# A change to a kernel

A Trainium2 kernel in raw Bass. Each change is traced through the code before it is run; then its result is given, and at the end why.

## The inputs

From the reference program:

~~~python
D_MODEL = 1024
BATCH = 1
SEQ = 256
DEPTH = 1
N_ATTN_HEADS = 8
HEAD_DIM = 64
D_ATTN = N_ATTN_HEADS * HEAD_DIM
ROT_DIM = HEAD_DIM // 4
ROPE_THETA = 500000.0
MOBA_BLOCK = 256
MOBA_TOPK = 3
MOBA_Q_CHUNK = 32
N_SSM_HEADS = 16
SSM_HEAD_DIM = 64
D_SSM = N_SSM_HEADS * SSM_HEAD_DIM
SSM_GROUPS = 2
SSM_HEADS_PER_GROUP = N_SSM_HEADS // SSM_GROUPS
D_STATE = 128
CONV_K = 4
SSD_CHUNK = 256
D_CONV = D_SSM + 2 * SSM_GROUPS * D_STATE
DT_MIN = 0.001
DT_MAX = 0.1
D_MIX = D_ATTN + D_SSM
D_IN_PROJ = 3 * D_ATTN + D_SSM + D_CONV + N_SSM_HEADS
SPLIT_POINTS = (D_ATTN, 2 * D_ATTN, 3 * D_ATTN, 3 * D_ATTN + D_SSM, 3 * D_ATTN + D_SSM + D_CONV)
D_FF = 2816
FFN_RESIDUAL_WEIGHT = 0.5
EPS = 1e-6
kernel_name = "hymba_moba_ssd_macaron_layer"
_drawn_inputs = setup_inputs
def setup_inputs(seed: int = 0) -> dict:
    key = jax.random.key(seed)
    ks = jax.random.split(key, 20)
    f32 = jnp.float32
    def normal(k, shape, scale):
        return jax.random.normal(k, shape, f32) * scale
    def gain(k, shape):
        return 1.0 + 0.02 * jax.random.normal(k, shape, f32)
    dt_init = jnp.exp(jax.random.uniform(ks[9], (DEPTH, N_SSM_HEADS), f32,
                                         math.log(DT_MIN), math.log(DT_MAX)))
    return {
        "x": normal(ks[0], (BATCH, SEQ, D_MODEL), 1.0),
        "ffn1_norm": gain(ks[1], (DEPTH, D_MODEL)),
        "ffn1_w1": normal(ks[2], (DEPTH, D_MODEL, D_FF), D_MODEL ** -0.5),
        "ffn1_w3": normal(ks[3], (DEPTH, D_MODEL, D_FF), D_MODEL ** -0.5),
        "ffn1_w2": normal(ks[4], (DEPTH, D_FF, D_MODEL), D_FF ** -0.5),
        "mix_norm": gain(ks[5], (DEPTH, D_MODEL)),
        "w_in": normal(ks[6], (DEPTH, D_MODEL, D_IN_PROJ), D_MODEL ** -0.5),
        "conv_w": normal(ks[7], (DEPTH, CONV_K, D_CONV), CONV_K ** -0.5),
        "conv_b": normal(ks[8], (DEPTH, D_CONV), 0.01),
        "dt_bias": dt_init + jnp.log(-jnp.expm1(-dt_init)),
        "A_log": jnp.log(jax.random.uniform(ks[10], (DEPTH, N_SSM_HEADS), f32, 1.0, 16.0)),
        "D_skip": 1.0 + 0.1 * jax.random.normal(ks[11], (DEPTH, N_SSM_HEADS), f32),
        "attn_out_norm": gain(ks[12], (DEPTH, D_ATTN)),
        "ssd_out_norm": gain(ks[13], (DEPTH, D_SSM)),
        "w_out": normal(ks[14], (DEPTH, D_MIX, D_MODEL), D_MIX ** -0.5),
        "ffn2_norm": gain(ks[15], (DEPTH, D_MODEL)),
        "ffn2_w1": normal(ks[16], (DEPTH, D_MODEL, D_FF), D_MODEL ** -0.5),
        "ffn2_w3": normal(ks[17], (DEPTH, D_MODEL, D_FF), D_MODEL ** -0.5),
        "ffn2_w2": normal(ks[18], (DEPTH, D_FF, D_MODEL), D_FF ** -0.5),
        "final_norm": gain(ks[19], (D_MODEL,)),
    }
def setup_inputs(seed=0):
    import zlib
    import numpy as np
    out = dict(_drawn_inputs(seed))
    spreads = {}
    factors = {'ffn1_norm': 4.797,
     'conv_b': 7.336,
     'attn_out_norm': 6.924,
     'ssd_out_norm': 4.88,
     'ffn2_norm': 8.0,
     'final_norm': 2.846}
    for name, (base, spread) in spreads.items():
        noise = np.random.default_rng([zlib.crc32(name.encode()), seed]).standard_normal(out[name].shape)
        drawn = base * np.exp(spread * noise) if base else spread * noise
        out[name] = jnp.asarray(drawn.astype(out[name].dtype))
    for name, factor in factors.items():
        out[name] = (out[name] * factor).astype(out[name].dtype)
    return out
~~~

## The kernel

This version passes the check below. Parts that the changes do not touch are left out, as marked.

~~~python
from contextlib import ExitStack
import numpy as np
import concourse.bass as bass
from concourse import mybir
P = 128
SEQ, D, F = 256, 1024, 2816
TT = SEQ // P
KD = D // P
HEADS, HD, ROT = 8, 64, 16
D_ATTN = HEADS * HD
SH, SP_, GROUPS = 16, 64, 2
D_SSM = SH * SP_
N_STATE, TAPS = 128, 4
D_CONV = D_SSM + 2 * GROUPS * N_STATE
D_IN = 3 * D_ATTN + D_SSM + D_CONV + SH
D_MIX = D_ATTN + D_SSM
CT = D_CONV // P
EPS = 1e-6
THETA = 500000.0
MASKED = -(2.0 ** 99)
RAW_SLOTS, HALF_SLOTS = 3, 6
HALF = 1024
FT = F // P
FI = FT // 2
PAIRS = FI - 1
MIX_UNIT0 = 3 * FI
CONV_ORDER = (8, 9, 10, 11, 0, 1, 2, 3, 4, 5, 6, 7)
CHUNKS = ("z0", "q", "k", "z1", "v")
M_CHUNK = {"z0": 0, "q": 16, "k": 20, "z1": 24, "v": 28}
M_CONV, M_OUT = 4, 32
CHUNK_COL = {"q": 0, "k": D_ATTN, "v": 2 * D_ATTN, "z0": 3 * D_ATTN, "z1": 3 * D_ATTN + 512}
OUT_ROWS = (4, 5, 6, 7, 8, 9, 10, 11, 0, 1, 2, 3)
# ... lines 33 to 41 stand in the diff
S1, S2, S3, S4 = range(4)
P_BANK = {1: 4, 2: 0, 3: 1, 4: 2, 5: 5, 6: 6, 7: 7}
GU_BANK = 3
C_ID, C_TRI, C_MASK, C_COS, C_SIN, C_SEL, C_AHEAD, C_END = 0, 128, 384, 512, 544, 576, 592, 848
LEAST = -3.0e38
DT_ROWS = 3 * SH
# ... lines 48 to 64 left out
def build(nc, x_in, w1s, w3s, w2s, norms, w_in, conv_w, conv_b, dt_bias, A_log, D_skip,
# ... lines 66 to 68 left out
    with ExitStack() as ctx:
        def sb(name, shape, dtype=f32):
            return ctx.enter_context(nc.sbuf_tensor(name, shape, dtype))
        def sem(name):
            return ctx.enter_context(nc.semaphore(name))
        raw = sb("raw", [P, RAW_SLOTS, 2 * HALF])
        w_hi = sb("w_hi", [P, HALF_SLOTS, HALF], f32r)
        w_lo = sb("w_lo", [P, HALF_SLOTS, HALF], f32r)
# ... lines 77 to 79 left out
        normed = sb("normed", [P, TT, D_MIX])
        norm_w = sb("norm_w", [P, 2, D])
# ... lines 82 to 91 left out
        sumsq = sb("sumsq", [P, 2, 10])
        mean_sq = sb("mean_sq", [P, 10])
# ... lines 94 to 99 stand in the diff
        gu_lo = sb("gu_lo", [P, 2, SEQ], f32r)
        bias_col = sb("bias_col", [DT_ROWS, 1])
        dtT = sb("dtT", [DT_ROWS, SEQ])
        conv_acc = sb("conv_acc", [P, 4, SEQ])
        silu_g = conv_acc[:, 0, :]
        x_tok = sb("x_tok", [P, TT, D_SSM])
        z_silu = sb("z_silu", [P, TT, D_SSM])
# ... lines 107 to 116 left out
        with ExitStack() as mixer:
            xbc, qT, kT = (mixer.enter_context(nc.sbuf_tensor(name, shape, f32)) for name, shape in (
# ... lines 119 to 124 left out
        w2_sum = x_tok[:, :, :].rearrange("p t d -> p (t d)").rearrange("p (b c) -> p b c", b=4)
# ... lines 126 to 133 left out
        bank = ctx.enter_context(nc.psum_tensor("bank", [P, 8, 512], f32))
        G_BANK, U_BANK = 4, 5
        PAIR_T_BANK = 6
# ... lines 137 to 156 left out
        norm_loaded = [sem(f"norm_loaded{n}") for n in range(4)]
# ... lines 158 to 162 left out
        wdt_hi_ready = sem("wdt_hi_ready")
        wdt_ready = sem("wdt_ready")
# ... lines 165 to 170 stand in the diff
        pool_step = sem("pool_step")
        weighed = sem("weighed")
        scaled_left = sem("scaled_left")
        scaled_right = sem("scaled_right")
        scaled = sem("scaled")
# ... lines 176 to 178 left out
        gate_done = sem("gate_done")
        up_done = sem("up_done")
# ... lines 181 to 197 left out
        last_ready = sem("last_ready")
        pair_copied = sem("pair_copied")
# ... lines 200 to 205 stand in the diff
        gu_split = sem("gu_split")
        pair_used = sem("pair_used")
# ... lines 208 to 211 left out
        acc_ready = sem("acc_ready")
# ... lines 213 to 308 left out
        def _(sp):
            def load_x(t, c):
                cols = slice(c * 512, (c + 1) * 512)
# ... lines 312 to 333 left out
            for n in range(2):
                if n == 0:
                    w2_load(0, 0, 0, False)
                else:
                    for kind in range(3):
                        u = MIX_UNITS - 3 + kind
                        sp.wait_ge(half_ready, MIX_HALF0 + 2 * u + 2)
# ... lines 341 to 346 left out
                if n == 0:
                    sp.dma_start(cst[:, P:], consts[:, P:]).then_inc(consts_loaded, 16)
# ... lines 349 to 354 left out
                w2_load(n, FI - 1, 0)
                if n == 0:
                    for u in range(2):
                        sp.wait_ge(half_ready, MIX_HALF0 - 1 + u)
                        mix_load(sp, u)
                if n == 0:
                    sp.wait_ge(last_ready, 2)
                    mix_load(sp, 2)
# ... lines 363 to 369 stand in the diff
            sp.wait_ge(out_stored, 16 * 2 * TT)
        @block.gpsimd
        def _(pool):
            steps = [0]
            def step(ins):
                steps[0] += 1
                ins.then_inc(pool_step, 1)
# ... lines 377 to 405 stand in the diff
                step(pool.tensor_scalar(m, sumsq[:, 0, col:col + 1], 1.0 / 512, EPS, ALU.mult, ALU.add))
                pool.tensor_tensor(rstd[:, col:col + 1], m, minus_half[:, :], ALU.pow).then_inc(rstd_ready, 1)
            def rotate(tok):
                v = tok[:, :, :].rearrange("p t (h d) -> p t h d", h=HEADS)
                for t in range(TT):
# ... lines 411 to 417 left out
                    pool.tensor_tensor(r, r, rot_t[:, t, :, :], ALU.add).then_inc(rotated, 1)
            def softplus():
# ... lines 420 to 427 left out
                step(pool.tensor_tensor(p, p, e, ALU.mult))
                step(pool.tensor_scalar(v, v, 0.0, None, ALU.max))
                step(pool.tensor_tensor(dt, p, v, ALU.add))
                pool.wait_ge(neg_a_ready, 1)
                step(pool.tensor_scalar(w, dt, -1.0, None, ALU.mult))
                pool.tensor_tensor(w, w, dts[:, 3, 0, :].unsqueeze(1).to_broadcast([P, TT, SH]),
                                   ALU.mult).then_inc(a_ready, 1)
            def fold(n):
# ... lines 436 to 441 stand in the diff
                        continue
                    xs = x[:, t, c * 512:(c + 1) * 512]
                    pool.tensor_tensor(xs, w2_sum[:, part, :], xs, ALU.add).then_inc(folded, 1)
            def params_loads():
# ... lines 446 to 450 left out
                pool.dma_start(bias_col[0:SH, :], dt_bias.rearrange("(h a) -> h a", a=1)).then_inc(params_loaded, 16)
# ... lines 452 to 468 stand in the diff
            softplus()
            pool.wait_ge(transposed, 8)
            for t in range(TT):
                for j in range(2):
                    pool.wait_ge(x_tok_ready, 2 * j + t + 1)
                    pool.tensor_tensor(
                        normed[:, t, D_ATTN + j * 512:D_ATTN + (j + 1) * 512].rearrange("p (h d) -> p h d", d=SP_),
                        x_tok[:, t, j * 512:(j + 1) * 512].rearrange("p (h d) -> p h d", d=SP_),
                        skip16[:, 8 * j:8 * j + 8].unsqueeze(2).to_broadcast([P, 8, SP_]), ALU.mult).then_inc(skip_ready, 1)
# ... lines 478 to 481 left out
            rotate(k_tok)
# ... lines 483 to 495 stand in the diff
                act.wait_ge(loaded, count)
                dst = w_hi[:, slot, :]
                act.activation(by_tile(dst) if columns else dst, src, ACT.Copy).then_inc(hi_ready, 1)
            def ffn_hi(n, i, odd, kind):
                _, slot, src = ffn_half(n, i, odd, kind)
                u0 = FFN_UNIT0[n] + kind
                split_hi(slot, src, raw_loaded[u0 % RAW_SLOTS], i * 16 + loads_count(u0), True)
            def rows_hi(odd, kind, low):
                rows_wait(act, odd, kind, low)
                act.activation(rows_part(w_hi[:, ffn_half(0, 0, odd, kind)[1], :], low), rows_src(odd, kind, low),
                               ACT.Copy).then_inc(hi_ready if low else top_hi_ready, 1)
            def first_scale(t, c):
                done, left = (scaled_right, False) if c else (scaled_left, True)
                act.wait_ge(first_weighed, 1 if left else 3)
                act.wait_ge(rstd_ready, t + 1)
                part = normed[:, t, c * 512:(c + 1) * 512]
                act.activation(part, part, ACT.Identity, scale=rstd[:, t:t + 1]).then_inc(done, 1)
# ... lines 513 to 520 stand in the diff
                u = MIX_UNIT0 + m // 2
                split_hi(slot, src, raw_loaded[u % RAW_SLOTS], loads_count(u), by_columns(m))
            def square_x(n, t, c):
                if n:
                    act.wait_ge(x_ready, 4 * (n - 1) + 2 * t + c + 1)
# ... lines 526 to 536 stand in the diff
                r, right = 2 * (n % 2) + t, normed[:, t, 512:1024]
                act.activation(right, right, ACT.Identity, scale=rstd[:, r:r + 1]).then_inc(scaled_right, 1)
            def hT_hi_part(count, bank_n, row, t):
                act.wait_ge(transposed, count)
                act.activation(hT_hi[:, row:row + 4, t * P:(t + 1) * P],
                               bank[:, bank_n, :].rearrange("p (k c) -> p k c", k=4), ACT.Copy).then_inc(hT_hi_ready, 1)
            def norm_hi(n, t):
                for j in range(2):
                    hT_hi_part(hT_count(n) + 2 * t + j + 1, T_BANKS[j], 4 * j, t)
# ... lines 546 to 552 left out
            def sum4_hi(n, i):
# ... lines 554 to 557 left out
                act.activation(w_hi[:, SPLIT_REST[n], 0:512], w2_sum[:, T4, :], ACT.Copy).then_inc(sum4_hi_ready, 1)
            def sums_hi_part(n, i):
# ... lines 560 to 563 left out
                act.activation(sums_hi[:, :, :], w2_sum[:, 0:3, :], ACT.Copy).then_inc(sums_hi_ready, 1)
# ... lines 565 to 610 left out
            def third_pair(n):
# ... lines 612 to 618 left out
                act.wait_ge(gate_done, looped(n, 2, 1) + 1)
# ... lines 620 to 623 left out
            def last_step(n):
                i = FI - 1
# ... lines 626 to 628 left out
                for j in range(2):
                    last_hi(n, j)
# ... lines 631 to 636 stand in the diff
                act.wait_ge(pair_done, 2 * n + t + 1)
                g = bank[:, t, :].rearrange("p (j c) -> p j c", j=2)[:, :, 0:P]
                dst = z_silu[:, t, 0:2 * P].rearrange("p (j c) -> p j c", j=2)
# ... lines 640 to 682 left out
            act.dma_start(norm_row, norms[0].rearrange("(a d) -> a d", a=1)).then_inc(norm_loaded[0], 16)
# ... lines 684 to 695 left out
            for c in range(2):
                act.wait_ge(x_loaded[2 + c], 16)
                square_x(0, 1, c)
# ... lines 699 to 716 stand in the diff
            act.activation(select_r[:, :], cst[:, C_SEL:C_SEL + SH], ACT.Copy).then_inc(consts_r, 1)
            norm_hi(1, 1)
            mix_hi(4)
            mix_hi(5)
# ... lines 721 to 723 left out
            def chunk_out(c, t, func, dst):
# ... lines 725 to 728 left out
                act.activation(dst[:, t, :], bank[:, chunk_bank(c) + t, :], func).then_inc(proj_out, 1)
            def first_tap(j):
# ... lines 731 to 736 left out
                act.activation(conv_acc[:, j % 4, :], bank[:, conv_bank(j), 0:SEQ], ACT.Identity,
                               bias=conv_p[:, TAPS, c:c + 1], scale=conv_p[:, TAPS - 1, c:c + 1]).then_inc(tap_ready, 1)
# ... lines 739 to 745 left out
            def decay_exp(h):
# ... lines 747 to 749 left out
                for s, (a, b) in enumerate(((0, 256), (256, 384))):
                    act.activation(decay[:, h % 2, a:b], bank[:, 4 + h % 2, a:b], ACT.Exp,
                                   bias=dts[:, 7, s, h:h + 1]).then_inc(decay_ready, 1)
            def square_mix(col, first_col, count):
                for t in range(TT):
                    act.wait_ge(gated, count + t + 1)
                    act.activation(conv_acc[:, 2 * t:2 * t + 2, :],
                                   normed[:, t, first_col:first_col + 512].rearrange("p (a b) -> p a b", a=2), ACT.Square,
                                   accum_out=sumsq[:, 0, col + t:col + t + 1]).then_inc(sq_ready, 1)
# ... lines 759 to 763 left out
            def softmax_exp(h):
                act.wait_ge(max_ready, h + 1)
                for t, (a, b) in enumerate(((0, 128), (128, 384))):
                    act.activation(probs[:, h % 2, a:b], probs[:, h % 2, a:b], ACT.Exp,
                                   bias=row_bias[:, h, t:t + 1], scale=HD ** -0.5,
                                   accum_out=row_sum[:, t, h:h + 1]).then_inc(probs_ready, 1)
# ... lines 770 to 854 left out
            square_x(2, 1, 0)
            square_x(2, 1, 1)
            scale_right(2, 1)
            norm_hi(2, 1)
            ffn_steps(1)
# ... lines 860 to 866 stand in the diff
        @block.vector
        def _(dve):
            steps = [0]
            def step(ins):
# ... lines 871 to 873 left out
            def split_lo(half, columns):
                h, slot, src = half
# ... lines 876 to 880 left out
            def ffn_lo(n, i, odd, kind):
                split_lo(ffn_half(n, i, odd, kind), True)
            def mix_lo(m):
                split_lo(mix_half(m), by_columns(m))
            def update_x(n, t, c):
                dve.wait_ge(acc_ready, 4 * (n - 1) + 2 * t + c + 1)
# ... lines 887 to 897 stand in the diff
            def first_weigh(t, c):
                dve.wait_ge(norm_spread, c + 1)
                cols = slice(c * 512, (c + 1) * 512)
                dve.tensor_tensor(normed[:, t, cols], x[:, t, cols], bank[:, 2 + c, :], ALU.mult).then_inc(first_weighed, 1)
            def rows_lo(odd, kind, low):
                slot, order = ffn_half(0, 0, odd, kind)[1], 2 * odd + kind + 1
                dve.wait_ge(hi_ready if low else top_hi_ready, order)
                return dve.tensor_tensor(rows_part(w_lo[:, slot, :], low), rows_src(odd, kind, low),
                                         rows_part(w_hi[:, slot, :].bitcast(f32), low), ALU.subtract)
# ... lines 907 to 913 stand in the diff
                dve.wait_ge(weighed, weighed_count(n, t) - 1)
                dve.wait_ge(rstd_ready, rstd_count(n) + t + 1)
                r, left = 2 * (n % 2) + t, normed[:, t, 0:512]
                dve.tensor_scalar(left, left, rstd[:, r:r + 1], None, ALU.mult).then_inc(scaled_left, 1)
            def norm_half(n, t, c):
                if t == 0:
                    dve.wait_ge(norm_loaded[n], 16)
                dve.wait_ge(rstd_ready, rstd_count(n) + t + 1)
                r, cols = 2 * (n % 2) + t, slice(c * 512, (c + 1) * 512)
# ... lines 923 to 930 left out
            def norm_lo(n, t):
                for j in range(2):
                    hT_lo_part(hT_count(n) + 2 * t + j + 1, T_BANKS[j], 4 * j, t)
# ... lines 934 to 984 left out
            def last_lo(n, j):
                slot = FFN_SLOT[n][j]
                dve.wait_ge(last_hi_ready, 2 * n + j + 1)
                dve.tensor_tensor(in_two(w_lo[:, slot, :]), w2_blocks(n, 0)[:, 2 * j:2 * j + 2, :],
                                  in_two(w_hi[:, slot, :].bitcast(f32)), ALU.subtract).then_inc(last_ready, 1)
            def fold_sums(n):
                dve.wait_ge(fold_copied, n + 1)
                dve.wait_ge(sums_ready, PAIRS * (n + 1))
                dve.wait_ge(last_products, 3 * n + 1)
                dve.scalar_tensor_tensor(w2_sum[:, T1, :], bank[:, P_BANK[6], :], 0.5, w2_sum[:, T4, :],
                                         ALU.mult, ALU.add).then_inc(fold_sum, 1)
                dve.wait_ge(fold_sum, 4 * n + 1)
                dve.wait_ge(last_products, 3 * n + 3)
                dve.scalar_tensor_tensor(w2_sum[:, T3, :], bank[:, P_BANK[7], :], 0.5, w2_sum[:, T1, :],
                                         ALU.mult, ALU.add).then_inc(fold_sum, 1)
# ... lines 1000 to 1009 stand in the diff
                dve.wait_ge(silu_ready, looped(n, i, odd) + 1)
                dve.wait_ge(gu_split, FT * n + 2 * i + odd)
                dve.tensor_tensor(gu[:, odd, :], bank[:, GU_BANK, SEQ:], silu_g, ALU.mult).then_inc(gu_ready, 1)
            def product_lo(n, i, odd, cols=SEQ):
                dve.wait_ge(gu_hi_ready, looped(n, i, odd) + 1)
                dve.tensor_tensor(gu_lo[:, odd, 0:cols], gu[:, odd, 0:cols], gu_hi[:, odd, 0:cols].bitcast(f32),
# ... lines 1016 to 1031 left out
            def third_pair(n):
# ... lines 1033 to 1044 left out
                ffn_lo(n, 3, 1, 1)
                product_lo(n, 2, 1)
            def last_step(n):
                i = FI - 1
                second_lo(n, i - 1, 1)
                up_silu(n, i, 0)
                product_lo(n, i, 0)
                for j in range(2):
# ... lines 1053 to 1058 stand in the diff
            def pair_mul(n, t):
                dve.wait_ge(pair_silu_ready, 2 * n + t + 1)
                gu_tok, s = (v[:, t, 0:2 * P].rearrange("p (j c) -> p j c", j=2) for v in (normed, z_silu))
                u = bank[:, t, :].rearrange("p (j c) -> p j c", j=2)[:, :, P:2 * P]
                dve.tensor_tensor(gu_tok, u, s, ALU.mult).then_inc(pair_gu_ready, 1)
# ... lines 1064 to 1117 left out
            dve.wait_ge(rstd_ready, 1)
            right = slice(512, 1024)
            dve.scalar_tensor_tensor(normed[:, 0, right], x[:, 0, right], rstd[:, 0:1], bank[:, 3, :],
                                     ALU.mult, ALU.mult).then_inc(scaled_right, 1)
# ... lines 1122 to 1133 left out
            dve.wait_ge(rstd_ready, 2)
            left = normed[:, 1, 0:512]
            dve.wait_ge(first_weighed, 2)
# ... lines 1137 to 1157 stand in the diff
                              ALU.subtract).then_inc(wdt_ready, 1)
            mix_lo(4)
            mix_lo(5)
            v, ncs = (dts[:, j, :, :] for j in (0, 7))
            def softplus_argument():
                dve.wait_ge(dt_done, 1)
                step(dve.tensor_copy(v, bank[:, 6, 0:TT * SH].rearrange("p (t h) -> p t h", t=TT)))
                dve.scalar_tensor_tensor(dts[:, 1, :, :], v, -1.0, v, ALU.mult, ALU.min).then_inc(dt_arg, 1)
            def atanh_argument():
# ... lines 1167 to 1170 left out
                dve.tensor_tensor(e, e, p, ALU.mult).then_inc(atanh_arg, 1)
# ... lines 1172 to 1252 left out
            for m in range(5, MIX_HALVES):
# ... lines 1254 to 1297 left out
                if m == 40:
                    for kind in range(2):
                        ffn_lo(1, 0, 0, kind)
            update_x(2, 0, 0)
            update_x(2, 0, 1)
            weigh_x(2, 0, 0)
            weigh_x(2, 0, 1)
            scale_left(2, 0)
# ... lines 1306 to 1313 stand in the diff
            norm_lo(2, 1)
            ffn_steps(1)
            fold_right(1, 0)
            update_x(3, 0, 0)
# ... lines 1318 to 1326 stand in the diff
            def three(dst, lhs, rhs, start, stop):
                pe.matmul(dst, lhs[0], rhs[0], start=start, stop=False, skip_group_check=True)
                pe.matmul(dst, lhs[0], rhs[1], start=False, stop=False, skip_group_check=True)
                return pe.matmul(dst, lhs[1], rhs[0], start=False, stop=stop, skip_group_check=True)
            def hT(k, part):
                return hT_hi[:, k, part], hT_lo[:, k, part]
            def w_cols(slot, k):
                return tuple(w[:, slot, k * P:(k + 1) * P] for w in (w_hi, w_lo))
            def tok(t):
                return slice(t * P, (t + 1) * P)
            def columns_product(slot, dst, part=slice(0, SEQ), tiles=range(KD)):
                for k in tiles:
                    last = three(dst[:, part], w_cols(slot, k), hT(k, part), k == 0, k == KD - 1)
# ... lines 1340 to 1358 left out
            def down_second(n, i):
# ... lines 1360 to 1363 left out
                for j in (6, 5, 7):
                    last = product(n, j, start, stop)
                    if stop:
                        last.then_inc(last_products, 1)
                product(n, 3, start, False).then_inc(second_products, 1)
            def down_last(n):
                pe.wait_ge(last_ready, 2 * n + 2)
# ... lines 1371 to 1382 stand in the diff
                if kind == 0 and not (isinstance(f, int) and f == 0):
                    pe.wait_ge(gu_ready, f)
                columns_product(slot, bank[:, GU_BANK, kind * SEQ:(kind + 1) * SEQ]).then_inc(up_done if kind else gate_done, 1)
# ... lines 1386 to 1395 left out
            def pair_product(n, t, odd):
                s, other = FFN_SLOT[n][2 * odd:2 * odd + 2]
                dst = bank[:, t, odd * 2 * P:(odd + 1) * 2 * P].rearrange("p (w c) -> p w c", w=2)
                for k in range(KD):
# ... lines 1400 to 1405 left out
                    last = three(dst, hT(k, tok(t)), tuple(w[:, s:other + 1:other - s, k * P:(k + 1) * P] for w in (w_hi, w_lo)),
                                 k == 0, k == KD - 1)
                return last
            def pair_transposes(n, t):
                pe.wait_ge(pair_gu_ready, 2 * n + t + 1)
                for j in range(2):
                    a = j * SEQ + t * P
                    last = pe.transpose(bank[:, PAIR_T_BANK, a:a + P], normed[:, t, j * P:(j + 1) * P], ident)
                last.then_inc(pair_T, 1)
            def keep_clock(count, b=U_BANK):
                for _ in range(count):
                    pe.matmul(bank[:, b, 0:P], ident, ident, start=True, stop=True)
# ... lines 1418 to 1475 left out
            def dt_transposes():
                pe.wait_ge(dtT_ready, 1)
                pe.wait_ge(consts_loaded, 16)
                for t in range(TT):
                    last = pe.matmul(bank[:, 6, t * SH:(t + 1) * SH], dtT[:, tok(t)], cst[0:DT_ROWS, C_SEL:C_SEL + SH],
# ... lines 1481 to 1495 left out
            def cumsum_T():
                pe.wait_ge(cs_tok_ready, 2)
                for j, t in enumerate((0, 1, 1)):
                    last = pe.transpose(bank[:, 7, j * P:(j + 1) * P], cs_rows[:, t, :], ident)
                last.then_inc(csT_done, 1)
            def cb_products():
                pe.wait_ge(xbc_ready, 4)
                for g in range(GROUPS):
                    b, c = xbc[:, 8 + g, :], xbc[:, 10 + g, :]
                    pe.matmul(bank[:, 4 + g, 0:SEQ], b[:, 0:P], c, start=True, stop=True)
                    pe.matmul(bank[:, 4 + g, SEQ:SEQ + P], b[:, P:SEQ], c[:, P:SEQ], start=True, stop=True).then_inc(cb_done, 1)
            def x_transposes(j):
# ... lines 1508 to 1512 left out
                for t in range(TT):
                    for k in range(4):
                        last = pe.transpose(bank[:, 6 + t, k * P:(k + 1) * P], xbc[:, 4 * j + k, tok(t)], ident)
                    last.then_inc(xT_done, 1)
            def chunk_part(m, t):
                b, q, slot = chunk_bank(chunk_of(m)), m % 4, mix_half(m)[1]
                for k in range(2):
                    last = three(bank[:, b + t, :], hT(2 * q + k, tok(t)),
                                 tuple(w[:, slot, k * 512:(k + 1) * 512] for w in (w_hi, w_lo)),
                                 q == 0 and k == 0, q == 3 and k == 1)
                return last
            def first_chunk():
                pe.wait_ge(params_loaded, 16 * 6)
# ... lines 1526 to 1536 stand in the diff
                        last = chunk_part(m, t)
                        if t == 1:
                            last.then_inc(half_used, 1)
                        elif m == 3:
                            last.then_inc(z0_first, 1)
# ... lines 1542 to 1604 left out
            def probs_transposes(h):
# ... lines 1606 to 1608 left out
                for a in range(3):
                    last = pe.transpose(bank[:, probs_bank(h), a * P:(a + 1) * P],
# ... lines 1611 to 1621 left out
            def out_part(j, t, c):
                slot = mix_half(M_OUT + j)[1]
                return three(bank[:, 2 * t + c, :], hT(mix_row(OUT_ROWS[j]), tok(t)),
                             tuple(w[:, slot, c * 512:(c + 1) * 512] for w in (w_hi, w_lo)), j == 0, j == 11)
            def out_half(j):
# ... lines 1627 to 1632 left out
                for t in range(TT):
# ... lines 1634 to 1636 left out
                    for c in range(2):
                        last = out_part(j, t, c)
                last.then_inc(half_used, 1)
            def out_attention():
                pe.wait_ge(hT_ready, 14)
                for c in range(2):
                    for j in range(8, 12):
                        if c == 0:
                            pe.wait_ge(half_ready, MIX_HALF0 + M_OUT + j + 1)
                        last = out_part(j, 0, c)
                    last.then_inc(acc_ready, 1)
# ... lines 1648 to 1657 stand in the diff
                if m < M_CONV + CT:
                    conv_half(m - M_CONV)
                elif m < M_OUT:
# ... lines 1661 to 1715 left out
def looped(n, i, odd):
    return (FT - 2) * n + 2 * i + (odd - 2)
# ... lines 1718 to 1721 left out
def sq_count(n, t):
    return (0, 4, 14, 18)[n] + 2 * t
def rstd_count(n):
    return (0, 2, 10, 12)[n]
def hT_count(n):
    return (0, 4, 14)[n]
def chunk_bank(c):
    return {"z0": 0, "q": 2, "k": 0, "z1": 2, "v": 0}[c]
# ... lines 1730 to 1759 left out
~~~

## The check

Each version is built for the chip and then run in the instruction-level simulator with its race detector on. The run must end, and the outputs must be finite and agree with the reference within bounds. A version can fail by a data race, a semaphore race, a deadlock, NaN or inf, wrong values, a read of memory that it has not written, or a refusal by the build. The simulator fills memory that was never written with NaN and refuses most reads of bytes that still belong to an earlier tile. The race detector takes semaphore waits and drains, with what follows from them, as order. Queue order serves between TensorE's matmuls and transposes, except in the row-tile case below; on another engine it does not order a compute instruction's write after an earlier compute instruction's read, whatever the distance. It also counts as data races, when nothing orders them, two engines on one PSUM bank and 32-partition quadrant, reads included; two matmuls from different row tiles of one tiling mode into one bank and quadrant; and two Pool instructions in which different Q7 cores both read or both write the same 16 partitions, the cores being counted from each operand's start partition. A wait on an engine's compute instruction covers its earlier compute instructions. Most reads of SBUF or PSUM bytes last written under another tensor's name are refused, padding included.

## Change 1, to the kernel above

~~~diff
--- before.py
+++ after.py
@@ -33,9 +33,9 @@
 MIX_HALVES = 12 + 4 * len(CHUNKS) + 12
 MIX_UNITS = MIX_HALVES // 2
 MIX_HALF0 = 4 * FI
-MIX_SLOT = (4, 5, 2, 3, 0, 1)
-FFN_SLOT = ((0, 1, 3, 5), (2, 3, 0, 1))
-SPLIT_LEFT, SPLIT_REST = 4, (2, 5)
+MIX_SLOT = (4, 3, 2, 5, 0, 1)
+FFN_SLOT = ((0, 1, 3, 5), (2, 5, 0, 1))
+SPLIT_LEFT, SPLIT_REST = 4, (2, 3)
 FFN_UNIT0 = (0, MIX_UNIT0 + MIX_UNITS)
 FFN_HALF0 = (0, MIX_HALF0 + MIX_HALVES)
 T1, T3, T2, T4 = range(4)
@@ -94,6 +94,8 @@
         rstd = sb("rstd", [P, 10])
         row_mean = sb("row_mean", [P, 4])
         minus_half = sb("minus_half", [P, 1])
+        eps = sb("eps", [P, 1])
+        last_sq = sb("last_sq", [P, 1])
         norm_row = norm_w[0:1, 0, :]
         ones_row = mix_w[0:1, D:D + P]
         gu_hi = sb("gu_hi", [P, 2, SEQ], f32r)
@@ -165,6 +167,7 @@
         x_ready = sem("x_ready")
         sq_ready = sem("sq_ready")
         rstd_ready = sem("rstd_ready")
+        eps_ready = sem("eps_ready")
         left_mean_ready = sem("left_mean_ready")
         mean_ready = sem("mean_ready")
         out_weighed = sem("out_weighed")
@@ -200,6 +203,7 @@
         fold_copied = sem("fold_copied")
         fold_sum = sem("fold_sum")
         folded = sem("folded")
+        left_folded = sem("left_folded")
         silu_ready = sem("silu_ready")
         gu_ready = sem("gu_ready")
         gu_hi_ready = sem("gu_hi_ready")
@@ -363,7 +367,7 @@
                     for u in range(3, MIX_UNITS):
                         sp.wait_ge(half_ready, MIX_HALF0 + 2 * (u - 3) + 2)
                         mix_load(sp, u)
-            for t, c in ((0, 0), (0, 1), (1, 0)):
+            for t, c in ((0, 1), (0, 0), (1, 0)):
                 sp.wait_ge(scaled_right if c else scaled_left, 6 + t + 1)
                 cols = slice(c * 512, (c + 1) * 512)
                 sp.dma_start(out[t * P:(t + 1) * P, cols], normed[:, t, cols]).then_inc(out_stored, 16)
@@ -377,29 +381,18 @@
                 pool.wait_ge(pool_step, steps[0])
             pool.memset(cs_rows[:, :, :], 0.0).then_inc(zeros_ready, 1)
             pool.memset(ones_row, 1.0).then_inc(ones_ready, 1)
+            pool.memset(eps[:, :], EPS).then_inc(eps_ready, 1)
             step(pool.memset(minus_half[:, :], -0.5))
             step(pool.memset(bias_col[:, :], 0.0))
-            def left_mean(n, t):
-                r = 2 * (n % 2) + t
-                pool.wait_ge(sq_ready, sq_count(n, t) + 1)
-                pool.tensor_scalar(mean_sq[:, r:r + 1], sumsq[:, 0, r:r + 1], EPS, None, ALU.add).then_inc(left_mean_ready, 1)
             def mean_power(n, t):
                 r = 2 * (n % 2) + t
                 pool.wait_ge(mean_ready, 2 * n + t + 1)
                 pool.tensor_tensor(rstd[:, r:r + 1], row_mean[:, r:r + 1], minus_half[:, :], ALU.pow).then_inc(rstd_ready, 1)
-            def row_rstd(n, t):
-                left_mean(n, t)
-                mean_power(n, t)
             def weigh_first():
                 left = slice(0, 512)
                 pool.wait_ge(norm_loaded[3], 16)
                 pool.wait_ge(x_ready, 9)
                 pool.tensor_tensor(normed[:, 0, left], x[:, 0, left], norm_w[:, 1, left], ALU.mult).then_inc(out_weighed, 1)
-            def scale_weighed():
-                left = normed[:, 0, 0:512]
-                pool.wait_ge(out_weighed, 1)
-                pool.wait_ge(rstd_ready, rstd_count(3) + 1)
-                pool.tensor_scalar(left, left, rstd[:, 2:3], None, ALU.mult).then_inc(scaled_left, 1)
             def mix_rstd(col, order):
                 pool.wait_ge(sq_ready, order)
                 m = mean_sq[:, col:col + 1]
@@ -436,6 +429,8 @@
                 for j, (t, c, part) in enumerate(((0, 0, T4), (0, 1, T1), (1, 1, T3), (1, 0, T3))):
                     if j == 0:
                         pool.wait_ge(fold_copied, n + 1)
+                    if j == 0 and n == 0:
+                        pool.wait_ge(gu_ready, looped(0, FI - 1, 1) + 1)
                     if j in (1, 2):
                         pool.wait_ge(fold_sum, 4 * n + j)
                     if j == 3 and n == 0:
@@ -452,17 +447,19 @@
                 pool.dma_start(norm_w[:, 1, :], norms[1].partition_broadcast(P)).then_inc(norm_loaded[1], 16)
                 pool.dma_start(mix_w[:, 0:D_ATTN], attn_norm.partition_broadcast(P)).then_inc(mix_w_loaded, 16)
                 pool.dma_start(mix_w[:, D_ATTN:], ssd_norm.partition_broadcast(P)).then_inc(mix_w_loaded, 16)
-            row_rstd(0, 0)
+            pool.wait_ge(sq_ready, 1)
+            pool.tensor_scalar(mean_sq[:, 0:1], sumsq[:, 0, 0:1], EPS, None, ALU.add).then_inc(left_mean_ready, 1)
+            mean_power(0, 0)
             slot = ffn_half(0, 0, 0, 0)[1]
             pool.wait_ge(hi_ready, 1)
             pool.tensor_tensor(rows_part(w_lo[:, slot, :], 1), rows_src(0, 0, 1),
                                rows_part(w_hi[:, slot, :].bitcast(f32), 1), ALU.subtract).then_inc(low_ready, 1)
-            row_rstd(0, 1)
+            mean_power(0, 1)
             pool.wait_ge(first_products, 2)
             params_loads()
             fold(0)
             for t in range(TT):
-                row_rstd(1, t)
+                mean_power(1, t)
             pool.dma_start(norm_w[:, 0, :], norms[2].partition_broadcast(P)).then_inc(norm_loaded[2], 16)
             pool.wait_ge(scaled_right, 4)
             pool.dma_start(norm_w[:, 1, :], norms[3].partition_broadcast(P)).then_inc(norm_loaded[3], 16)
@@ -483,13 +480,11 @@
             for col in range(4, 10):
                 mix_rstd(col, col + 5)
             for t in range(TT):
-                row_rstd(2, t)
+                mean_power(2, t)
             fold(1)
-            left_mean(3, 0)
             weigh_first()
-            mean_power(3, 0)
-            scale_weighed()
-            row_rstd(3, 1)
+            for t in range(TT):
+                mean_power(3, t)
         @block.scalar
         def _(act):
             def split_hi(slot, src, loaded, count, columns):
@@ -513,8 +508,12 @@
             def mix_hi(m):
                 if m == 0:
                     act.wait_ge(first_products, PAIRS)
+                if m == 1:
+                    act.wait_ge(gate_done, looped(0, FI - 1, 1) + 1)
                 if m == 2:
                     act.wait_ge(second_products, PAIRS)
+                if m == 3:
+                    act.wait_ge(up_done, looped(0, FI - 1, 1) + 1)
                 if HALF_SLOTS <= m < MIX_HALVES:
                     act.wait_ge(half_used, m - HALF_SLOTS + 1)
                 _, slot, src = mix_half(m)
@@ -526,11 +525,36 @@
                 cols, r = slice(c * 512, (c + 1) * 512), 2 * (n % 2) + t
                 act.activation(z_silu[:, t, cols], x[:, t, cols], ACT.Square, scale=D ** -0.5,
                                accum_out=sumsq[:, c, r:r + 1]).then_inc(sq_ready, 1)
+                if c == 0 and n + t > 0:
+                    act.wait_ge(eps_ready, 1)
+                    act.wait_ge(sq_ready, sq_count(n, t) + 1)
+                    act.activation(mean_sq[:, r:r + 1], sumsq[:, 0, r:r + 1], ACT.Identity,
+                                   bias=eps[:, :]).then_inc(left_mean_ready, 1)
                 if c == 1:
                     act.wait_ge(sq_ready, sq_count(n, t) + 2)
                     act.wait_ge(left_mean_ready, 2 * n + t + 1)
                     act.activation(row_mean[:, r:r + 1], sumsq[:, 1, r:r + 1], ACT.Identity,
                                    bias=mean_sq[:, r:r + 1]).then_inc(mean_ready, 1)
+            def square_last():
+                for j in range(2):
+                    act.wait_ge(x_ready, 12 + j)
+                    cols = slice(512 + j * SEQ, 512 + (j + 1) * SEQ)
+                    act.activation(z_silu[:, 1, cols], x[:, 1, cols], ACT.Square, scale=D ** -0.5,
+                                   accum_out=last_sq[:, :] if j else sumsq[:, 1, 3:4]).then_inc(sq_ready, 1)
+                    act.wait_ge(sq_ready, sq_count(3, 1) + 2 + j)
+                    if j == 0:
+                        act.wait_ge(left_mean_ready, 8)
+                        act.activation(mean_sq[:, 3:4], sumsq[:, 1, 3:4], ACT.Identity,
+                                       bias=mean_sq[:, 3:4]).then_inc(left_mean_ready, 1)
+                    else:
+                        act.wait_ge(left_mean_ready, 9)
+                        act.activation(row_mean[:, 3:4], last_sq[:, :], ACT.Identity,
+                                       bias=mean_sq[:, 3:4]).then_inc(mean_ready, 1)
+            def scale_out():
+                act.wait_ge(out_weighed, 1)
+                act.wait_ge(rstd_ready, rstd_count(3) + 1)
+                left = normed[:, 0, 0:512]
+                act.activation(left, left, ACT.Identity, scale=rstd[:, 2:3]).then_inc(scaled_left, 1)
             def scale_right(n, t):
                 act.wait_ge(weighed, weighed_count(n, t))
                 act.wait_ge(rstd_ready, rstd_count(n) + t + 1)
@@ -631,6 +655,7 @@
                 fold_copy(n)
                 if n == 0:
                     mix_hi(0)
+                    mix_hi(1)
                 silu(n, i, 1)
                 product_hi(n, i, 1)
             def pair_silu(n, t):
@@ -699,18 +724,17 @@
             first_scale(1, 1)
             norm_hi(0, 1)
             ffn_steps(0)
-            mix_hi(1)
             act.wait_ge(params_loaded, 16 * 6)
             act.activation(wdt_parts[:, :, 0:SH], wdt[:, :, :], ACT.Copy).then_inc(wdt_hi_ready, 1)
             act.activation(wdt_parts[:, :, SH:2 * SH], wdt[:, :, :], ACT.Copy).then_inc(wdt_hi_ready, 1)
             mix_hi(2)
+            mix_hi(3)
             square_x(1, 0, 0)
             square_x(1, 0, 1)
             scale_right(1, 0)
+            norm_hi(1, 0)
             square_x(1, 1, 0)
-            norm_hi(1, 0)
             square_x(1, 1, 1)
-            mix_hi(3)
             act.wait_ge(consts_loaded, 16)
             act.activation(ident_r[:, :], ident, ACT.Copy).then_inc(consts_r, 1)
             act.activation(mask_r[:, :], cst[:, C_MASK:C_MASK + P], ACT.Copy).then_inc(consts_r, 1)
@@ -860,7 +884,8 @@
             for c in range(2):
                 square_x(3, 0, c)
             square_x(3, 1, 0)
-            square_x(3, 1, 1)
+            square_last()
+            scale_out()
             scale_right(3, 1)
             act.wait_ge(scaled_right, 8)
             act.dma_start(out[P:2 * P, 512:1024], normed[:, 1, 512:1024]).then_inc(out_stored, 16)
@@ -887,11 +912,20 @@
                 if n != 2:
                     if c:
                         dve.wait_ge(fold_sum, 4 * (n // 2) + 3 + t)
+                    elif (n, t) == (1, 1):
+                        dve.wait_ge(left_folded, 1)
                     else:
-                        dve.wait_ge(folded, 4 * (n // 2) + 3 * t + 1)
+                        dve.wait_ge(folded, 3 * (n // 2) + 3 * t + 1)
                 xs = x[:, t, c * 512:(c + 1) * 512]
                 dve.scalar_tensor_tensor(xs, bank[:, 2 * t + c, :], 1.0 if n == 2 else 0.5, xs,
                                          ALU.mult, ALU.add).then_inc(x_ready, 1)
+            def update_last():
+                dve.wait_ge(fold_sum, 8)
+                for j in range(2):
+                    dve.wait_ge(acc_ready, 12 + j)
+                    cols = slice(512 + j * SEQ, 512 + (j + 1) * SEQ)
+                    xs = x[:, 1, cols]
+                    dve.scalar_tensor_tensor(xs, bank[:, P_BANK[1] if j else 3, 0:SEQ], 0.5, xs, ALU.mult, ALU.add).then_inc(x_ready, 1)
             def scale_both(n, t):
                 norm_half(n, t, 0).then_inc(scaled_left, 1)
                 norm_half(n, t, 1).then_inc(scaled_right, 1)
@@ -907,7 +941,7 @@
             def weigh_x(n, t, c):
                 if t == 0:
                     dve.wait_ge(norm_loaded[n], 16)
-                dve.wait_ge(x_ready, 4 * (n - 1) + 2 * t + c + 1)
+                dve.wait_ge(x_ready, 4 * (n - 1) + 2 * t + c + 1 + (n + t + c == 5))
                 cols = slice(c * 512, (c + 1) * 512)
                 dve.tensor_tensor(normed[:, t, cols], x[:, t, cols], norm_w[:, n % 2, cols], ALU.mult).then_inc(weighed, 1)
             def scale_left(n, t):
@@ -1000,10 +1034,10 @@
             def fold_left():
                 xs = x[:, 1, 0:512]
                 dve.wait_ge(fold_sum, 2)
-                dve.tensor_tensor(xs, w2_sum[:, T3, :], xs, ALU.add).then_inc(folded, 1)
+                dve.tensor_tensor(xs, w2_sum[:, T3, :], xs, ALU.add).then_inc(left_folded, 1)
             def fold_right(n, t):
                 dve.wait_ge(last_products, 3 * n + 2)
-                dve.wait_ge(folded, 4 * n + t + 2)
+                dve.wait_ge(folded, 3 * n + t + 2)
                 xs = x[:, t, 512:1024]
                 dve.scalar_tensor_tensor(xs, bank[:, P_BANK[5], :], 0.5, xs, ALU.mult, ALU.add).then_inc(fold_sum, 1)
             def up_silu(n, i, odd):
@@ -1053,6 +1087,7 @@
                     last_lo(n, j)
                 if n == 0:
                     mix_lo(0)
+                    mix_lo(1)
                 up_silu(n, i, 1)
                 product_lo(n, i, 1)
                 fold_sums(n)
@@ -1137,21 +1172,20 @@
             dve.tensor_scalar(left, left, rstd[:, 1:2], None, ALU.mult).then_inc(scaled_left, 1)
             norm_lo(0, 1)
             ffn_steps(0)
-            mix_lo(1)
+            fold_left()
             update_x(1, 0, 0)
             fold_right(0, 0)
             update_x(1, 0, 1)
             weigh_x(1, 0, 0)
             weigh_x(1, 0, 1)
-            fold_left()
             scale_left(1, 0)
             update_x(1, 1, 0)
             fold_right(0, 1)
+            norm_lo(1, 0)
             update_x(1, 1, 1)
-            norm_lo(1, 0)
             mix_lo(2)
+            mix_lo(3)
             scale_both(1, 1)
-            mix_lo(3)
             norm_lo(1, 1)
             dve.wait_ge(wdt_hi_ready, 2)
             dve.tensor_tensor(wdt_parts[:, :, 2 * SH:], wdt[:, :, :], wdt_parts[:, :, 0:SH].bitcast(f32),
@@ -1306,8 +1340,8 @@
             norm_lo(2, 0)
             update_x(2, 1, 0)
             weigh_x(2, 1, 0)
+            ffn_lo(1, 0, 1, 0)
             update_x(2, 1, 1)
-            ffn_lo(1, 0, 1, 0)
             weigh_x(2, 1, 1)
             scale_left(2, 1)
             ffn_lo(1, 0, 1, 1)
@@ -1318,9 +1352,9 @@
             update_x(3, 0, 1)
             fold_right(1, 1)
             update_x(3, 1, 0)
-            update_x(3, 1, 1)
+            update_last()
+            weigh_x(3, 1, 1)
             norm_half(3, 0, 1).then_inc(scaled_right, 1)
-            weigh_x(3, 1, 1)
             norm_half(3, 1, 0).then_inc(scaled_left, 1)
         @block.tensor
         def _(pe):
@@ -1371,12 +1405,17 @@
                 pe.wait_ge(gu_split, FT * (n + 1))
                 for t in range(TT):
                     for c in range(2):
-                        for j in range(2):
-                            slot = FFN_SLOT[n][j]
-                            last = three(bank[:, 2 * t + c, :], (gu_hi[:, j, tok(t)], gu_lo[:, j, tok(t)]),
-                                         tuple(w[:, slot, c * 512:(c + 1) * 512] for w in (w_hi, w_lo)),
-                                         t + c + 1 - j == 3, j == 1)
-                        last.then_inc(acc_ready, 1)
+                        width = 256 if n + t + c == 3 else 512
+                        for a in range(0, 512, width):
+                            if a:
+                                pe.wait_ge(fold_copied, 2)
+                            for j in range(2):
+                                slot = FFN_SLOT[n][j]
+                                b = P_BANK[1] if a else 2 * t + c
+                                last = three(bank[:, b, 0:width], (gu_hi[:, j, tok(t)], gu_lo[:, j, tok(t)]),
+                                             tuple(w[:, slot, c * 512 + a:c * 512 + a + width] for w in (w_hi, w_lo)),
+                                             t + c + 1 - j == 3, j == 1)
+                            last.then_inc(acc_ready, 1)
             def gate_or_up(n, i, odd, kind):
                 f, (h, slot, _) = looped(n, i, odd), ffn_half(n, i, odd, kind)
                 pe.wait_ge(half_ready, h + 1)
@@ -1526,11 +1565,11 @@
                 pe.transpose(bank[:, G_BANK, 0:(TAPS + 1) * CT], conv_rows[:, :],
                              cst[0:(TAPS + 1) * CT, C_ID:C_ID + (TAPS + 1) * CT]).then_inc(conv_rows_T, 1)
                 norm_transposes(1, 0)
-                keep_clock(5, chunk_bank("z0"))
+                keep_clock(4, chunk_bank("z0"))
                 for t in range(TT):
                     for m in range(4):
                         pe.wait_ge(hT_ready, 4 + 2 * t + m // 2 + 1)
-                        if t == 0 and m == 2:
+                        if t == 0 and m == 3:
                             norm_transposes(1, 1)
                         if t == 0:
                             pe.wait_ge(half_ready, MIX_HALF0 + m + 1)
@@ -1648,10 +1687,11 @@
                 for j in (8, 9):
                     out_part(j, 1, 0)
                     out_part(j, 1, 1).then_inc(half_used, 1)
+                out_part(10, 1, 0)
                 norm_transposes(2, 0)
-                for c in range(2):
-                    out_part(10, 1, c)
-                    out_part(11, 1, c).then_inc(acc_ready, 1)
+                out_part(11, 1, 0).then_inc(acc_ready, 1)
+                out_part(10, 1, 1)
+                out_part(11, 1, 1).then_inc(acc_ready, 1)
             first_chunk()
             dt_product()
             for m in range(M_CONV, M_OUT + 8):
~~~

### Trace

**Step 1. Hunks in order.**
- Slot tables: MIX_SLOT, FFN_SLOT[1] and SPLIT_REST[1] swap w_hi/w_lo slots 3 and 5.
- New `eps`, `last_sq` [P,1]; new semaphores `eps_ready`, `left_folded`.
- SP: output order becomes (0,1), (0,0), (1,0).
- Pool: memset of `eps`; `left_mean`, `row_rstd`, `scale_weighed` go; `fold` gains a `gu_ready` wait; the tail is now weigh_first and two `mean_power` calls.
- ACT: waits for m=1 and m=3; left mean inside `square_x`; `square_last`; `scale_out`; mix_hi(1) and mix_hi(3) earlier; norm_hi(1,0) earlier.
- DVE: `folded` counts, `update_last`, `weigh_x` count, `fold_left`, mix_lo(1) and mix_lo(3) earlier, norm_lo(1,0) earlier, ffn_lo(1,0,1,0) earlier; in the tail weigh_x(3,1,1) goes before norm_half(3,0,1).
- PE: `down_last` splits its last group over banks 3 and 4; keep_clock is shorter; transposes move.

**Step 2. Slots at the first mix halves.** m=0..5 take slots 4,3,2,5,0,1. FFN 0 holds slot 3 for odd gates and slot 5 for odd ups. looped(0,10,1)=19, so mix_hi(1) waits gate_done 20 (the last odd gate) and mix_hi(3) waits up_done 20. Slot 2 (SPLIT_REST[0]) keeps second_products 10. DVE's w_lo write follows through hi_ready in `split_lo`, whose lines are left out.
Can mix_hi(1) before silu(10,1) block? Gate (10,1) needs gu_ready 19, given by up_silu(10,0), which DVE issues before mix_lo(1). No ffn_lo stands in DVE's printed last_step, so none is behind that wait. PE's driver is left out. No cycle appears in the printed lines.

**Step 3. Slots at the end.** m=38..43 take slots 2,5,0,1,4,3, if `mix_half` (left out) goes modulo 6. FFN_SLOT[1] is (2,5,0,1), SPLIT_LEFT is 4, SPLIT_REST[1] is 3. This is the old arrangement with 3 and 5 exchanged. The slice `s:other+1:other-s` gives 2:6:3, which is slots 2 and 5: two entries, as `w=2` needs.

**Step 4. Left means.** left_mean_ready: Pool gives 1, then ACT gives 2 to 8, and square_last gives 9. Pool's increment comes first, since square_x(0,0,1) waits for 1 before ACT adds its own (that call is left out; its count is fixed by the wait). `eps` is written by Pool's memset, and ACT waits for eps_ready 1 before its read. sq_ready for (3,1): 20+1=21 after square_x(3,1,0), then 22 and 23; square_last waits for 22 and 23. Its waits on 8 and 9 also order the accesses to mean_sq[:,3:4]. last_sq is written with accum_out at j=1 and read after sq_ready 23.

**Step 5. Fold counts.** fold(0) gives folded 1..3, as j=3 is skipped; fold(1) gives 4..7. update_x(3,0,0) waits 3+0+1=4 and update_x(3,1,0) waits 7. fold_right waits 2,3 and then 5,6, the j=1 and j=2 increments. left_folded covers x[:,1,0:512] for update_x(1,1,0). fold_left waits fold_sum 2, the write of T3. Pool's gu_ready 20 comes from up_silu(10,1), which does not wait for Pool.

**Step 6. The split last group.** n+t+c==3 holds only for n=1,t=1,c=1. a=0 writes bank 3, columns 0:256; a=256 writes bank 4, columns 0:256, after fold_copied 2. `start` is true at j=0 in both. The Trainium skill's PSUM page says that first_mm clears the bits of the whole bank on the written quadrants; each group has its own bank, and none is interleaved with it. acc_ready runs 9,10,11,12,13, and update_last waits 12 and 13. x_ready reaches 13; weigh_x(3,1,1) waits 8+2+1+1+1=13. While DVE reads bank 3, PE is in bank 4. Nothing fails here.

**Step 7. Early reorderings.** norm_hi(1,0) and norm_lo(1,0) depend on transposes of the scaled (1,0) rows, which both engines have issued by then. PE's norm_transposes(1,1) at m=3 needs scale_both(1,1), behind mix_lo(3) on DVE; mix_hi(3) needs up_done 20 and its raw data, both independent of that PE point. No cycle.

**Step 8. Who increments scaled_right at the end?** It stands at 6 after three norms. norm_half(3,0,1) on DVE adds one, scale_right(3,1) on ACT adds one. SP waits `scaled_right` >= 7 and then reads normed[:,0,512:1024], DVE's product. Is DVE's increment ordered before ACT's? ACT waits for `weighed` (from weigh_x(3,1,1)) and rstd_ready 14. Before the change DVE issued norm_half(3,0,1) and then weigh_x(3,1,1), so the `weighed` wait covered norm_half. Now the order is

`update_last()`, `weigh_x(3, 1, 1)`, `norm_half(3, 0, 1).then_inc(scaled_right, 1)`.

The `weighed` wait covers only weigh_x and what stands before it. Does rstd_ready 14 cover it? It comes from Pool after mean_ready 8, which comes from ACT's square_last after x_ready 13; x_ready 13 is update_last's increment, before norm_half. No path contains norm_half(3,0,1). ACT's increment can therefore be the seventh, and SP's wait can be met by either one.

**Step 9. Who increments scaled_left at the end?** Six again, then scale_out on ACT for (0,0) and norm_half(3,1,0) on DVE. SP waits 7 to store (0,0) and 8 to store (1,0). Formerly Pool issued scale_weighed before the pow that gave rstd_ready 14, and DVE's norm_half(3,1,0) waited on that 14, so the increments were ordered. Now rstd 14 follows square_last, while `scale_out()` comes after square_last on ACT:

`square_last()`, `scale_out()`, `scale_right(3, 1)`.

DVE's wait on rstd_ready 14 reaches back to square_last's last activation only. Its increment and scale_out's are unordered. If DVE's is the seventh, SP stores normed[:,0,0:512] while ACT may still be writing it. Lines 923 to 930 of norm_half are left out; the printed waits are norm_loaded and rstd_ready.

**Step 10. Does SP's order repair either?** SP takes (0,1) first, so its first exposed wait is scaled_right 7. A pass there proves neither scale_out nor norm_half(3,0,1). ACT's later `scaled_right` >= 8 needs both increments, is sound, and guards only its own store.

**Step 11. Weighing.** Slots, counts, banks and folds close. Two final SP waits can each be met by increments of two unordered engines. The missing order holds on every schedule as a matter of the dependency graph, even if timing often gives the right data. SP's scaled_right 7 is met first, then scaled_left 7. The possible early read of normed follows from the same fault and ranks behind the semaphore race. The forecast is a semaphore race at the output stores.

Verdict before the run: it fails with a semaphore race (chance of passing: 5 in 100).

### Result

The version failed with a data race.

~~~text
RaceCondition: Single-core race (core 0)
READ(norm_w) without proper synchronization with prior op WRITE(norm_w) that updates norm_loaded3 to 16, but this READ only waited on norm_loaded3 >= 0. The prior op is SDMA packets on SWDGE queue 0 (qPoolDynamic) engines 0,1,2,3,4,5,6,7,8,9,10,11,12,13,14,15 (#10 on engine 0).
Prior Instruction I-298 :  PL DMACopy wait:S[scaled_right]>=4 out=[dt.float32@norm_w_set+1024:[[2048, 128], [1, 1024]]] in=[dt.float32@in_final_norm_set:[[0, 128], [1, 1024]]] queue=qPoolDynamic mode=Copy oob_is_err=True cce_op=AluOpType.bypass single_packet=False ant_dge_precooked=False  update:S[norm_loaded3]+=16
Current Instruction I-2719 : DVE TensorTensor wait:S[x_ready]>=13 out=[dt.float32@normed_set+2048:[[3072, 128], [1, 512]]] in=[dt.float32@x_set+1536:[[2048, 128], [1, 512]], dt.float32@norm_w_set+1536:[[2048, 128], [1, 512]]] op=AluOpType.mult  update:S[weighed]++1
~~~

## Trying a fix

The current instruction, `weigh_x(3, 1, 1)` on DVE, reads `norm_w[:, 1, 512:1024]`; the prior one is Pool's DMA of `norms[3]`, which gives `norm_loaded3` 16. `weigh_x` waits for `norm_loaded[n]` only at t == 0, and n = 3 has no such call. Before the change `norm_half(3, 0, 1)` stood first and made that wait. The swapped lines removed it; x_ready 13 proves nothing about the DMA. The repair must order the first read after that DMA, here by a norm_loaded[3] wait before it. Restoring the order supplies it and also lets `weighed` order DVE's seventh scaled_right before ACT's, which a bare load wait would leave open. The same lack of order stands at scaled_left 7, between `scale_out` and `norm_half(3, 1, 0)`: DVE must wait for 7 before adding the eighth.

~~~diff
--- before.py
+++ after.py
@@ -1354,6 +1354,7 @@
             update_x(3, 1, 0)
             update_last()
+            norm_half(3, 0, 1).then_inc(scaled_right, 1)
             weigh_x(3, 1, 1)
-            norm_half(3, 0, 1).then_inc(scaled_right, 1)
+            dve.wait_ge(scaled_left, 7)
             norm_half(3, 1, 0).then_inc(scaled_left, 1)
         @block.tensor
~~~

`norm_half(3, 0, 1)` waits for norm_loaded[3] before any DVE read of the final gain, and its scaled_right increment precedes `weighed`, hence ACT's. The scaled_left wait counts six earlier increments and scale_out's, which needs only Pool's weighing, rstd_ready 13 and square_last, all independent of DVE's last instruction, so no deadlock closes. The remaining risk is a fault hidden behind this one, most likely in the moved slots or the split group, whose driver lines are partly left out. Chance of passing: 82 in 100.

The patched version passed the check.

The run confirms that the patched version meets no reported race, deadlock or wrong value; it was not run on a chip. The restored order cures the fault and gives up weighing ahead of `norm_half(3, 0, 1)`. Waits for `norm_loaded[3]` before `weigh_x` and for `scaled_right` 7 on ACT before `scale_right(3, 1)` should keep it; that form was not run. `dve.wait_ge(scaled_left, 7)` holds DVE's last scaling behind `scale_out`; no run tested that line alone.

## Why change 1 failed

A read of bytes that a DMA writes must be ordered after that DMA's completion, for example by a wait for its full completion increment, made by the reading engine or reached through what it waits for. The rule comes from the message and from the Trainium skill's DMA page: only the full increment shows that the data has landed. Pool's own wait in `weigh_first` does not help, because no printed path leads from it back to DVE before this read. Formerly `weigh_x` inherited the wait of the call in front of it.

A chip lacks that order too. A late transfer would give wrong weights, but the DMA is issued far earlier, after `scaled_right` reaches 4, so visible harm is uncertain (not run).

The trace in hindsight. Step 8 is right in what it finds but left the gap. It quoted the swapped order of the two DVE calls and asked only which later waits lost cover of `norm_half`. It never asked which waits inside `norm_half` had covered `weigh_x`. Step 9 even named `norm_loaded` among the printed waits of `norm_half`. Setting `if t == 0:` in both helpers against their arguments would have shown the gap. Step 6 traced `weigh_x` to `x_ready` 13 and stopped there; its "Nothing fails here" is false, because that call's read of `norm_w` had lost its load wait. Step 11 then forecast a semaphore race at the stores and missed the data race, although `weigh_x` comes earlier on DVE.

The second fault, two unordered engines incrementing `scaled_right` and `scaled_left` before SP's waits for 7, follows from the printed code, as steps 8 and 9 found, but no run shows it. For `scaled_left` it also rests on lines 923 to 930 of `norm_half`, which are left out, adding no wait that would order the two. The patched version does not have it: `weighed` again puts DVE's increment of `scaled_right` before ACT's, and DVE's wait for `scaled_left` 7 puts ACT's increment before its own.

To carry over. When two calls on one engine are swapped, list the waits inside each for its actual arguments, conditional ones such as `if t == 0:` included, and check that the call now first still has every wait its reads and writes need.
